# Batched attention weights times values, head by head, on one core

A Trainium2 kernel in Tile, and a series of changes to it. Each change is traced through the code, then its result is given.

The kernel works through 48 units, two for each group of four heads: Pool loads attention weights with a cast to bf16 into `abf`, and PE transposes them as fp32 words into four PSUM banks, from which VectorE and ScalarE copy them to `at`. For each group PE also spreads the rows of `v` by matmul into the layout of `vbf`, then accumulates eight matmuls per product, transposes the result back through `ot` and `px`, and ScalarE, with VectorE sharing the last unit, gathers it in the five slots of `osb`. Pool stores the first eighteen groups and SP the last six. Apart from the first load, into `v32`, the work is ordered by hand-written semaphores inside one critical section: `s_abf` and `s_second` for loads, `s_t` and `s_cp` for the transpose banks, `s_half`, `s_free` and `s_vr` raised by SP, and `s_osb`, `s_held` and `s_end` for the stores. The `s_end` count is awaited by VectorE after `tc.compile()`.

## The reference

~~~python
import numpy as np
def setup_inputs():
    batch, n_heads, seq, head_dim = 8, 12, 1024, 64
    return {
        "attn_weights": np.random.randn(batch, n_heads, seq, seq).astype(np.float32),
        "v": np.random.randn(batch, n_heads, seq, head_dim).astype(np.float32),
    }
def reference(attn_weights: np.ndarray, v: np.ndarray) -> np.ndarray:
    return np.einsum('bhqs,bhsd->bhqd', attn_weights, v).astype(np.float32)
import numpy as _np_drawn
_drawn = setup_inputs
def setup_inputs():
    _np_drawn.random.seed(5946337)
    return _drawn()
~~~

## The kernel

This version passes the check below.

~~~python
from contextlib import ExitStack
import concourse.bass as bass
import concourse.tile as tile
from concourse import bass_utils, mybir
from concourse.bass import ds, ts
from concourse._compat import with_exitstack
@with_exitstack
def kernel_body(
    ctx: ExitStack,
    tc: tile.TileContext,
    attn_weights: bass.AP,
    v: bass.AP,
    out: bass.AP,
):
    nc = tc.nc
    fp32 = mybir.dt.float32
    bf16 = mybir.dt.bfloat16
    PE, DVE, ACT = (getattr(mybir.EngineType, x) for x in ("PE", "DVE", "Activation"))
    B, H, Q, S = attn_weights.shape
    D = v.shape[-1]
    NH = B * H
    P = 128
    VH = 4
    VP = P // VH
    G = Q // VP // 2
    GH = G // 2
    HP = P // 2
    KW = S // (2 * P)
    SB = S // P
    V8 = 2 * VH
    VB = S // (P // V8) // SB
    VR = 32
    NV = NH // VH
    NU = 2 * NV
    HELD_FROM = NV - 10
    BY_SYNC = NV - 6
    NO = 8 + 2
    V_SLOT = 4
    V_AT_ONCE = 4
    V_LOADS = {2: 2, **{q: V_AT_ONCE for q in range(V_AT_ONCE, NV, V_AT_ONCE)}}
    HALVED = NU - 2
    BURSTS = {8: ((0, 8),), 16: ((8, 2), (10, 4))}
    ENDS = [2 * q + 2 for q in BURSTS] + [HALVED]
    WHOLE = [n - m for m, n in zip([0] + ENDS, ENDS)]
    def slot(q):
        return q % NO // 2
    attn_q = attn_weights.rearrange("b (hq four) (p r) s -> (b hq) (four p) (r s)", four=VH, p=VP)
    out_h = out.rearrange("b h q d -> (b h) q d")
    def out_n(q, fours):
        return out_h[ds(q * VH, fours * VH)].rearrange(
            "(n eight) (p r) d -> (eight p) n (r d)", eight=V8, p=P // V8
        )
    v_h = v.rearrange("b h q d -> (b h) q d")
    def v_n(q, fours):
        return v_h[ds(q * VH, fours * VH)].rearrange(
            "(n eight) (p r) d -> (eight p) n (r d)", eight=V8, p=P // V8
        )
    def on_dve(g):
        return g % 8 in (0, 2, 4, 5, 7)
    def count_of(g):
        return sum(on_dve(x) == on_dve(g) for x in range(g + 1))
    PER_DVE = sum(on_dve(g) for g in range(G))
    PER_ACT = G - PER_DVE
    s_end = nc.alloc_semaphore("s_end")
    sem = tc.alloc_semaphore
    sb = lambda name, shape, dt: nc.alloc_sbuf_tensor(name, shape, dt).ap()
    ident = sb("ident", [P, P], fp32)
    spread = sb("spread", [P, V8, P + VB - 1], bf16)
    abf = [sb(f"abf{i}", [P, G, S], bf16) for i in range(2)]
    at = sb("at", [P, G, KW, P, 2], bf16)
    vr = sb("vr", [P, V_AT_ONCE // 2, VB, SB * D], bf16)
    vbf = sb("vbf", [P, SB, VH, D], bf16)
    ot = sb("ot", [P, GH, P], fp32)
    osb = sb("osb", [P, NO // 2, 4 * G, D], fp32)
    v32 = osb[:, V_SLOT // 2, ds(0, 2 * G)].rearrange("p r d -> p (r d)")
    v_first = v_n(0, 2)[:, 0].rearrange("p (half x) -> p half x", half=2)
    vr_first = vr[:, 0].rearrange("p (half b) x -> p half (b x)", half=2)
    bank = [nc.alloc_psum_tensor(f"bank{i}", [P, 512], fp32).ap() for i in range(8)]
    pt = [b.rearrange("p (k j) -> p k j", k=KW) for b in bank[:4]]
    po = bank[4:6]
    px = bank[6:8]
    s_abf = [sem(f"s_abf{i}") for i in range(2)]
    s_second = {n: sem(f"s_second{n}") for n in range(HALVED, NU)}
    s_v0, s_v, s_cast = sem("s_v0"), sem("s_v"), sem("s_cast")
    s_osb = sem("s_osb")
    s_held = sem("s_held")
    s_t = {True: sem("s_t_dve"), False: sem("s_t_act")}
    s_sp, s_m = sem("s_sp"), sem("s_m")
    s_back = sem("s_back")
    s_cp = [sem(f"s_cp{g}") for g in range(G - 4)]
    s_last, s_ot, s_vbf = sem("s_last"), sem("s_ot"), sem("s_vbf")
    s_out, s_fin = sem("s_out"), sem("s_fin")
    s_const, s_vr = sem("s_const"), sem("s_vr")
    s_half, s_free = sem("s_half"), sem("s_free")
    nc.sync.dma_start(out=v32, in_=v_first[:, 0])
    with tc.tile_critical(sync_engine=mybir.EngineType.Pool, no_gpsimd_drain=True):
        pe = nc.tensor
        def transpose_g(a, g, n):
            if g >= 4:
                pe.wait_ge(s_cp[g - 4], n)
            words = a[:, g].bitcast(fp32).rearrange("p (c k) -> p k c", k=KW)
            for k in range(KW):
                last = pe.matmul(
                    out=pt[g % 4][:, k],
                    lhsT=words[:, k],
                    rhs=ident,
                    is_transpose=True,
                    start=(k == 0),
                    stop=(k == KW - 1),
                )
            last.then_inc(s_t[on_dve(g)])
        def spread_v(n, banks):
            for pair in ((0, 2), (1, 3)):
                for b in range(VB):
                    for h in pair:
                        j = n % 2 * VH + h
                        rows = ds(j * (P // V8) // VR * VR, VR)
                        last = pe.matmul(
                            out=banks[h],
                            lhsT=spread[rows, j, ds(VB - 1 - b, P)],
                            rhs=vr[rows, n // 2, b],
                            start=(b == 0),
                            stop=(b == VB - 1),
                        )
                        if b == VB - 1:
                            last.then_inc(s_sp)
        def transpose_back():
            for j0 in range(0, GH, 4):
                for j in range(4):
                    last = pe.matmul(
                        out=px[j0 // 4][:, ds(j * P, P)],
                        lhsT=ot[:, j0 + j],
                        rhs=ident,
                        is_transpose=True,
                        start=(j == 0),
                        stop=(j == 3),
                    )
                last.then_inc(s_back)
        def multiply(outs, h, half):
            n = 0
            for kw in range(KW):
                for par in range(2):
                    last = pe.matmul(
                        out=outs,
                        lhsT=vbf[:, 2 * kw + par, h],
                        rhs=at[:, ds(half * GH, GH), kw, ds(h * VP, VP), par],
                        start=(n == 0),
                        stop=(n == SB - 1),
                    )
                    n += 1
            return last
        def pe_unit(i, n, both, loaded, it):
            pe.wait_ge(*loaded)
            for g in range(G):
                if g == GH:
                    pe.wait_ge(s_half, n)
                transpose_g(abf[i], g, n)
            pe.wait_ge(s_ot, both)
            if i == 0:
                pe.wait_ge(s_vr, it)
                which = pe.snap((it - 1) % V_AT_ONCE)
                with pe.If(which > 1):
                    with pe.If(which > 2):
                        spread_v(3, po + px)
                    with pe.Else():
                        spread_v(2, po + px)
                with pe.Else():
                    with pe.If(which > 0):
                        spread_v(1, po + px)
                    with pe.Else():
                        spread_v(0, po + px)
                pe.wait_ge(s_vbf, it * 4)
            transpose_back()
            pe.wait_ge(s_last, both)
            for hp in range(2):
                for h in range(2):
                    for half in range(2):
                        outs = po[hp][ds(half * D, D), ds(h * GH * VP, GH * VP)]
                        last = multiply(outs, 2 * hp + h, half)
                last.then_inc(s_m)
        pe.wait_ge(s_const, 4)
        with nc.Fori(1, NV + 1, 1, engines=(PE,)) as it:
            loaded = pe.snap(it * 16)
            second = pe.snap(it * 2)
            first = pe.snap(second - 1)
            both = pe.snap(it * 4)
            pe_unit(0, first, pe.snap(both - 2), (s_abf[0], loaded), it)
            pe_unit(1, second, both, (s_abf[1], loaded), it)
        pe.wait_ge(s_ot, 2 * (NU + 1))
        transpose_back()
        def engine(dve):
            eng = nc.vector if dve else nc.scalar
            copy = nc.vector.tensor_copy if dve else nc.scalar.copy
            per = PER_DVE if dve else PER_ACT
            e = 0 if dve else 1
            def spread_copy(h, ps, count):
                eng.wait_ge(s_sp, count)
                copy(
                    out=vbf[:, :, h], in_=ps.rearrange("p (k d) -> p k d", k=SB)
                ).then_inc(s_vbf)
            def back_copy(rows, n, k, count):
                eng.wait_ge(s_back, count)
                for pp in range(2):
                    last = copy(
                        out=rows[ds(n // 2 % 2 * HP, HP), ds(pp * 2 * G + n % 2 * G, G)].rearrange(
                            "p (half j) d -> p j half d", half=2
                        )[:, ds(4 * k, 4)],
                        in_=px[k][ds(pp * HP, HP)].rearrange(
                            "p (j half d) -> p j half d", half=2, d=D
                        ),
                    )
                return last
            def back_copies(rows, n, count, free=None):
                if free is not None:
                    eng.wait_ge(s_free, free)
                for k in range(2):
                    last = back_copy(rows, n, k, count + k + 1)
                last.then_inc(s_out)
            def copy_g(g, count):
                eng.wait_ge(s_t[dve], count)
                ins = copy(
                    out=at[:, g].rearrange("c k j two -> c (k j two)"),
                    in_=bank[g % 4].bitcast(bf16),
                )
                if g < G - 4:
                    ins.then_inc(s_cp[g])
                elif g == (G - 1 if dve else G - 2):
                    ins.then_inc(s_last)
            def product(count):
                eng.wait_ge(s_m, count)
                copy(
                    out=ot.rearrange("c j (pp h p) -> c h j pp p", pp=2, h=VH)[:, ds(2 * e, 2)],
                    in_=po[e].rearrange("c (h j p pp) -> c h j pp p", h=2, j=GH, pp=2),
                ).then_inc(s_ot)
            mine = [g for g in range(G) if on_dve(g) == dve]
            def unit(n, base, rows, free):
                of_t, of_sp, of_back, of_m = base
                for g in mine:
                    copy_g(g, of_t + (n * per + count_of(g)))
                if n % 2 == 0:
                    spread_copy(e, po[e], of_sp + (2 * n + 2 * e + 2))
                    spread_copy(2 + e, px[e], of_sp + (2 * n + 2 * e + 2))
                if not dve:
                    back_copies(rows, (n - 1) % un, of_back + 2 * n, free)
                product(of_m + (2 * n + e + 1))
            un = 4
            with nc.Fori(1, NU // un + 1, 1, engines=(DVE if dve else ACT,)) as it:
                base = [eng.snap(it * (un * k) - un * k) for k in (per, 2, 2, 2)]
                if dve:
                    for n in range(un):
                        unit(n, base, None, None)
                else:
                    now = eng.snap((it - 1) % (NO // 2))
                    before = eng.snap((it + (NO // 2 - 2)) % (NO // 2))
                    free = eng.snap(it + 0)
                    for n, q in enumerate((before, now, now, now)):
                        rows = osb[:, ds(q, 1)].rearrange("p one r d -> p (one r) d")
                        unit(n, base, rows, free if n == 1 else None)
            k = 1 - e
            back_copy(osb[:, slot(NV - 1)], NU - 1, k, 2 * NU + k + 1).then_inc(s_fin)
        nc.vector.memset(ident, 0.0).then_inc(s_const)
        nc.vector.memset(spread, 0.0).then_inc(s_const)
        for h in range(2):
            nc.vector.memset(ot[:, :, ds(h * HP, HP)], 0.0).then_inc(s_ot)
        for half in range(2):
            part = ds(half * (SB * D * VB // 4), SB * D * VB // 4)
            last = nc.vector.tensor_copy(out=vr_first[:, 0, part], in_=v32[:, part])
        last.then_inc(s_cast)
        engine(True)
        engine(False)
        nc.scalar.wait_ge(s_held, 16 * (BY_SYNC - HELD_FROM) // 2)
        pool = nc.gpsimd
        def load_attn(n):
            pieces = [(0, G)] if n < HALVED else [(0, GH), (GH, GH)]
            for g0, gn in pieces:
                pool.dma_start(
                    out=abf[n % 2][:, ds(g0, gn)].rearrange("p g s -> p (g s)"),
                    in_=attn_q[n // 2][:, ds((n % 2 * G + g0) * S, gn * S)],
                ).then_inc(s_abf[n % 2] if g0 == 0 else s_second[n], 16)
        def load_v(q, fours):
            pool.dma_start(
                out=vr[:, ds(q % V_AT_ONCE // 2, fours // 2)].rearrange("p n b x -> p n (b x)"),
                in_=v_n(q, fours),
            ).then_inc(s_v, 16)
        def store(q, fours, eng, done, ready=None):
            eng.wait_ge(s_out, ready or 2 * (q + fours) + 1)
            at_slot = osb[:, ds(slot(q), fours // 2)].rearrange("p n r d -> p n (r d)")
            eng.dma_start(
                out=out_n(q, fours), in_=at_slot,
                **({"single_packet": True} if eng is pool and fours == 2 else {}),
            ).then_inc(done, 16)
        def store_2(q):
            store(q, 2, pool, s_held)
        load_attn(0)
        pool.dma_start(out=vr_first[:, 1], in_=v_first[:, 1]).then_inc(s_v0, 16)
        load_attn(1)
        tc.wait_critical_data_deps()
        pool.wait_ge(s_const, 2)
        pool.affine_select(
            out=ident,
            in_=ident,
            compare_op=mybir.AluOpType.not_equal,
            fill=1.0,
            base=0,
            pattern=[[-1, P]],
            channel_multiplier=1,
        ).then_inc(s_const)
        pool.wait_ge(s_const, 3)
        pool.affine_select(
            out=spread,
            in_=spread,
            compare_op=mybir.AluOpType.not_equal,
            fill=1.0,
            base=VB - 1,
            pattern=[[-P, V8], [-1, P + VB - 1]],
            channel_multiplier=VB,
        ).then_inc(s_const)
        for n in range(NU - 2):
            q, i = n // 2, n % 2
            if i == 0 and q + 1 in V_LOADS:
                pool.wait_ge(s_sp, 4 * (q + 1))
                load_v(q + 1, V_LOADS[q + 1])
            pool.wait_ge(s_t[True], (n + 1) * PER_DVE)
            load_attn(n + 2)
            if i == 0 and q in BURSTS:
                for q0, fours in BURSTS[q]:
                    store(q0, fours, pool, s_osb)
        for q in range(HELD_FROM, BY_SYNC, 2):
            store_2(q)
        pool.drain()
        nc.sync.sem_inc(s_free, NO // 2)
        nc.sync.sem_inc(s_half, WHOLE[0])
        nc.sync.wait_ge(s_cast, 1)
        nc.sync.wait_ge(s_v0, 16)
        nc.sync.sem_inc(s_vr, 2)
        for k in range(1, NV // 2):
            stored = 2 * (k - 1)
            if stored in BURSTS:
                done = list(BURSTS).index(stored)
                nc.sync.wait_ge(s_osb, 16 * sum(len(BURSTS[x]) for x in BURSTS if x <= stored))
                nc.sync.sem_inc(s_free, sum(fours for _, fours in BURSTS[stored]) // 2)
                nc.sync.sem_inc(s_half, WHOLE[done + 1])
            if 2 * k in V_LOADS:
                nc.sync.wait_ge(s_v, 16 * (1 + list(V_LOADS).index(2 * k)))
                nc.sync.sem_inc(s_vr, V_LOADS[2 * k])
        for n in range(HALVED, NU):
            nc.sync.wait_ge(s_second[n], 16)
            nc.sync.sem_inc(s_half)
        nc.sync.wait_ge(s_osb, 16 * sum(len(x) for x in BURSTS.values()))
        for q in range(BY_SYNC, NV - 2, 2):
            store(q, 2, nc.sync, s_end)
        nc.sync.wait_ge(s_fin, 2)
        store(NV - 2, 2, nc.sync, s_end, NU)
    tc.close()
    tc.compile()
    nc.vector.wait_ge(s_end, 16 * (NV - BY_SYNC) // 2)
    nc.vector.sem_clear(s_end)
_INS = ['attn_weights', 'v']
_OUTS = [((8, 12, 1024, 64), 'float32')]
def kernel(**inputs):
    import numpy as _np
    import concourse.bacc as _bacc
    import concourse.tile as _tile
    from concourse import mybir as _mybir
    from concourse.bass_utils import run_bass_kernel_spmd as _run
    nc = _bacc.Bacc("TRN2", target_bir_lowering=False, num_devices=1)
    arrays, args = {}, []
    for name in _INS:
        a = _np.ascontiguousarray(inputs[name])
        if a.dtype.kind in "iu":
            a = a.astype(_np.int64)
        arrays[f"in_{name}_dram"] = a
        args.append(nc.dram_tensor(f"in_{name}_dram", a.shape, _mybir.dt.from_np(a.dtype), kind="ExternalInput").ap())
    for i, (shape, dtype) in enumerate(_OUTS):
        dt = _mybir.dt.from_np(_np.dtype(dtype))
        args.append(nc.dram_tensor(f"out_{i}_dram", shape, dt, kind="ExternalOutput").ap())
    with _tile.TileContext(nc) as tc:
        kernel_body(tc, *args)
    r = _run(nc, [arrays], core_ids=[0])
    got = tuple(r.results[0][f"out_{i}_dram"] for i in range(len(_OUTS)))
    return got[0]
~~~

## The check

Each version is built for the chip and then run in the instruction-level simulator with its race detector on. The run must end, and the outputs must be finite and agree with the reference within bounds. A version can fail by a data race (a PSUM bank conflict among them), a semaphore race, a deadlock, NaN or inf, wrong values, a read of memory that it has not written, or a refusal by the build. The simulator fills memory that was never written with NaN and refuses most reads of bytes that still belong to an earlier tile. Tile gives a tile its slot at its first write; tiles of one tag take their slots in the order in which the code first writes them, while other ready work may be reordered; a deadlock over slots is found when the kernel is built.

## Change 1, to the kernel above

~~~diff
--- before.py
+++ after.py
@@ -178,14 +178,17 @@
                         outs = po[hp][ds(half * D, D), ds(h * GH * VP, GH * VP)]
                         last = multiply(outs, 2 * hp + h, half)
                 last.then_inc(s_m)
-        pe.wait_ge(s_const, 4)
-        with nc.Fori(1, NV + 1, 1, engines=(PE,)) as it:
-            loaded = pe.snap(it * 16)
-            second = pe.snap(it * 2)
-            first = pe.snap(second - 1)
-            both = pe.snap(it * 4)
-            pe_unit(0, first, pe.snap(both - 2), (s_abf[0], loaded), it)
-            pe_unit(1, second, both, (s_abf[1], loaded), it)
+        with nc.Fori(0, NV + 1, 1, engines=(PE,)) as it:
+            with pe.If(it > 0):
+                pe.wait_ge(s_const, 4)
+                second = pe.snap(it * 2)
+                pe_unit(
+                    0, pe.snap(second - 1), pe.snap(it * 4 - 2), (s_abf[0], pe.snap(it * 16)), it
+                )
+            with pe.If(it > 0):
+                pe_unit(
+                    1, pe.snap(it * 2), pe.snap(it * 4), (s_abf[1], pe.snap(it * 16)), it
+                )
         pe.wait_ge(s_ot, 2 * (NU + 1))
         transpose_back()
         def engine(dve):
~~~

The PE loop now starts at 0 instead of 1, and the `s_const` wait, the snapped counts and both `pe_unit` calls move inside `pe.If(it > 0)` blocks. Two things are to be checked: whether every semaphore count that `pe_unit` waits for matches its unit when `it` runs from 1 to `NV`, and whether the `s_const` wait comes before every matmul that reads `ident` or `spread`.

With `it` from 1 to 24, `pe.snap(second - 1)` gives 1, 3 up to 47 and `pe.snap(it * 4 - 2)` gives 2 up to 94; the second call gets 2 to 48 and 4 to 96. `s_cp`, `s_half`, `s_ot` and `s_last` are awaited against these, and `s_abf` against 16 to 384, so each executed count fits its unit.

`pe.wait_ge(s_const, 4)` stands ahead of the first `pe_unit` in its block, and `it` equal to 0 issues no matmul. Every matmul that reads `ident` or `spread` therefore follows that wait.

What decides is the range of the registers. `nc.Fori(0, NV + 1, 1, engines=(PE,))` bounds `it` by 0 and 24, so `second - 1` spans -1 to 47 and `it * 4 - 2` spans -2 to 94. `pe.If(it > 0)` skips the body at 0 but does not narrow that interval. The build needs a lower bound of zero for an awaited register, and in the first call `pe.wait_ge(s_half, n)` and `pe.wait_ge(s_ot, both)` have none. On a chip the guard would keep the negative values unused; the build's rule is what is broken.

Verdict: the build refuses it.

Result: the version was refused by the build.

~~~text
negative_wait: it waits on a semaphore against a negative constant, or a register that may be negative, for which a chip waits for ever: leave such a wait out: ['PE_tmp_152', 'PE_tmp_87']
loaded_wait: it waits on a semaphore against a value that is loaded from memory and that nothing bounds; a chip waits for ever on a negative one: load it with value_load(min_val=, max_val=), which asserts them, or wait against max(value, 0): ['PE_tmp_152', 'PE_tmp_87']
~~~

## Change 2, to the kernel above

~~~diff
--- before.py
+++ after.py
@@ -40,7 +40,7 @@
     V_LOADS = {2: 2, **{q: V_AT_ONCE for q in range(V_AT_ONCE, NV, V_AT_ONCE)}}
     HALVED = NU - 2
     BURSTS = {8: ((0, 8),), 16: ((8, 2), (10, 4))}
-    ENDS = [2 * q + 2 for q in BURSTS] + [HALVED]
+    ENDS = [2 * q + 2 for q in BURSTS] + [NU]
     WHOLE = [n - m for m, n in zip([0] + ENDS, ENDS)]
     def slot(q):
         return q % NO // 2
@@ -91,7 +91,7 @@
     s_last, s_ot, s_vbf = sem("s_last"), sem("s_ot"), sem("s_vbf")
     s_out, s_fin = sem("s_out"), sem("s_fin")
     s_const, s_vr = sem("s_const"), sem("s_vr")
-    s_half, s_free = sem("s_half"), sem("s_free")
+    s_go, s_half, s_free = sem("s_go"), sem("s_half"), sem("s_free")
     nc.sync.dma_start(out=v32, in_=v_first[:, 0])
     with tc.tile_critical(sync_engine=mybir.EngineType.Pool, no_gpsimd_drain=True):
         pe = nc.tensor
@@ -151,6 +151,7 @@
             return last
         def pe_unit(i, n, both, loaded, it):
             pe.wait_ge(*loaded)
+            pe.wait_ge(s_go, n)
             for g in range(G):
                 if g == GH:
                     pe.wait_ge(s_half, n)
@@ -329,7 +330,8 @@
             store_2(q)
         pool.drain()
         nc.sync.sem_inc(s_free, NO // 2)
-        nc.sync.sem_inc(s_half, WHOLE[0])
+        nc.sync.sem_inc(s_go, WHOLE[0])
+        nc.sync.sem_inc(s_half, HALVED)
         nc.sync.wait_ge(s_cast, 1)
         nc.sync.wait_ge(s_v0, 16)
         nc.sync.sem_inc(s_vr, 2)
~~~

The change adds a semaphore `s_go` that `pe_unit` waits for before each unit, makes `NU` the last of `ENDS`, and raises `s_go` by `WHOLE[0]` and `s_half` by `HALVED` at the start. Two things are to be checked: whether `s_half` still holds back the second half of the last two units until `s_second` arrives, and whether `s_go` reaches every `n` up to `NU`.

`ENDS` is now 18, 34, 48, so `WHOLE` is 18, 16, 14. SP raises `s_half` by `HALVED`, 46, and at `k` equal to 5 the line `nc.sync.sem_inc(s_half, WHOLE[done + 1])` adds 16, giving 62. Units 47 and 48 ask for 47 and 48, so `s_second` no longer holds back their second halves. That is a fault, but it lies at the end of the loop.

`s_go` has one increment, `nc.sync.sem_inc(s_go, WHOLE[0])`, worth 18. PE passes `pe.wait_ge(s_go, n)` for units 1 to 18 and stops in the tenth trip, where `n` is 19.

With no transposes of unit 19, VectorE and ScalarE wait on `s_t`, and `s_t[True]` stays at 18 times 10, 180. Pool at `n` equal to 18 waits for 190, so it never reaches 22, where `load_v` of group 12 would bring `s_v` from 48 to 64. SP waits for that 64 at `k` equal to 6. Nothing left on SP raises `s_go`, so all engines stand still long before unit 47.

Verdict: it deadlocks.

Result: the version deadlocked.

~~~text
DeadlockException: Deadlock detected!
simulate(): machine quiescent with 42 timeline(s) still parked — deadlock:
  core 0 I-1052: parked on SemWait { wait: SyncWait { sync_type: semaphore, id: 106, ant_name: Some("s_v"), wait_mode: sem_ge_imm, wait_value: Some(64), wait_reg: None }, receive_overhead_ns: 0 }
  core 0 I-649: parked on SemWait { wait: SyncWait { sync_type: semaphore, id: 110, ant_name: Some("s_t_dve"), wait_mode: sem_ge_reg, wait_value: None, wait_reg: Some("DVE_tmp_646") }, receive_overhead_ns: 7 }
  core 0 I-651: parked on DeviceAcquire { device: Engine { engine: DVE, component: WAIT_STAGE }, role: OTHER, parts: DeviceParts { mask: 65535, mode: 0 } }
  core 0 I-72: parked on DeviceAcquire { device: Engine { engine: PE, component: WAIT_STAGE }, role: OTHER, parts: DeviceParts { mask: 65535, mode: 0 } }
[cut]
~~~

## Change 3, to the kernel above

~~~diff
--- before.py
+++ after.py
@@ -62,6 +62,7 @@
     PER_DVE = sum(on_dve(g) for g in range(G))
     PER_ACT = G - PER_DVE
     s_end = nc.alloc_semaphore("s_end")
+    s_held = nc.alloc_semaphore("s_held")
     sem = tc.alloc_semaphore
     sb = lambda name, shape, dt: nc.alloc_sbuf_tensor(name, shape, dt).ap()
     ident = sb("ident", [P, P], fp32)
@@ -83,7 +84,6 @@
     s_second = {n: sem(f"s_second{n}") for n in range(HALVED, NU)}
     s_v0, s_v, s_cast = sem("s_v0"), sem("s_v"), sem("s_cast")
     s_osb = sem("s_osb")
-    s_held = sem("s_held")
     s_t = {True: sem("s_t_dve"), False: sem("s_t_act")}
     s_sp, s_m = sem("s_sp"), sem("s_m")
     s_back = sem("s_back")
@@ -268,7 +268,6 @@
         last.then_inc(s_cast)
         engine(True)
         engine(False)
-        nc.scalar.wait_ge(s_held, 16 * (BY_SYNC - HELD_FROM) // 2)
         pool = nc.gpsimd
         def load_attn(n):
             pieces = [(0, G)] if n < HALVED else [(0, GH), (GH, GH)]
@@ -353,6 +352,8 @@
         store(NV - 2, 2, nc.sync, s_end, NU)
     tc.close()
     tc.compile()
+    nc.vector.wait_ge(s_held, 16 * (BY_SYNC - HELD_FROM) // 2)
+    nc.vector.sem_clear(s_held)
     nc.vector.wait_ge(s_end, 16 * (NV - BY_SYNC) // 2)
     nc.vector.sem_clear(s_end)
 _INS = ['attn_weights', 'v']
~~~

The change allocates `s_held` with `nc.alloc_semaphore`, and replaces the ScalarE wait for it inside the critical section with a VectorE wait and clear after `tc.compile()`. Two things are to be checked: whether nothing inside the critical section or in `tc.close()` depends on the `store_2` transfers having landed, and whether the final wait on `s_held` counts every one of those transfers before the clear.

The `store_2` transfers read `osb` at `slot(14)` and `slot(16)`, slots 2 and 3. ScalarE fills slot `(it - 1) % 5` in trip `it` and in the first unit of trip `it + 1`, so these are written for groups 14 to 17 in trips 8 to 10 and would be reused from trips 13 and 14, but `nc.Fori(1, NU // un + 1, 1, ...)` ends with trip 12. `s_free` reaches 5 + 4 + 3 = 12, the 5 at the start and the rest from the two entries of `BURSTS`. The stores go to distinct heads of `out`, which nothing reads. No buffer in the critical section needs these transfers to have landed, and `s_held` no longer belongs to `tc`, so `tc.close()` does not take its count away.

`for q in range(HELD_FROM, BY_SYNC, 2)` runs for 14 and 16, two transfers of 16 increments each, 32 in all. The final wait is for `16 * (18 - 14) // 2`, also 32, which is the whole total, so it passes only with both landed. `nc.vector.sem_clear(s_held)` follows it on the same engine, with no increment left. The three SP stores make `s_end` 48, as awaited next.

Verdict: it passes the check.

Result: the version passed the check.

## Change 4, to the kernel above

~~~diff
--- before.py
+++ after.py
@@ -353,6 +353,8 @@
         store(NV - 2, 2, nc.sync, s_end, NU)
     tc.close()
     tc.compile()
+    nc.vector.wait_ge(s_held, 16 * (BY_SYNC - HELD_FROM) // 2)
+    nc.vector.sem_clear(s_held)
     nc.vector.wait_ge(s_end, 16 * (NV - BY_SYNC) // 2)
     nc.vector.sem_clear(s_end)
 _INS = ['attn_weights', 'v']
~~~

The change adds a VectorE wait for `s_held` and a clear of it after `tc.compile()`, while the ScalarE wait inside the critical section stays. Two things are to be checked: whether the ScalarE wait on `s_held` is ordered before the VectorE clear, and whether `s_held`, allocated with `tc.alloc_semaphore`, still holds the awaited count after `tc.close()`.

`nc.scalar.wait_ge(s_held, 16 * (BY_SYNC - HELD_FROM) // 2)` is issued by ScalarE inside the critical section, and asks for 32. The two `store_2` transfers give 16 each, so it passes once both have landed. The VectorE wait and clear are issued after `tc.close()` and `tc.compile()`, behind the end of the critical section on all engines, so the ScalarE wait comes before the clear.

`s_held` comes from `sem = tc.alloc_semaphore`. `tc.close()` ends the context that owns it and returns its semaphores at 0. `s_end`, which is awaited after the close, comes from `nc.alloc_semaphore` instead and is cleared by its own line.

The order of events is therefore fixed. Groups 14 to 17 are stored and `s_held` stands at 32; ScalarE passes; `tc.close()` sets the count to 0; VectorE then waits for 32. The only two transfers that increment `s_held` have already landed, and they were counted before the reset. VectorE never passes, and neither its clear nor the wait for `s_end` is reached.

Verdict: it deadlocks.

Result: the version deadlocked.

~~~text
DeadlockException: Deadlock detected!
simulate(): machine quiescent with 1 timeline(s) still parked — deadlock:
  The program has branches, so an instruction said to be still to come may never run.
  Core 0: DVE is stuck at I-1230 (ISA, kernel.py:357): s_held (Sem109) is 0 and must be >= 32. Everything found on this core that adds to it has run; PL I-1032 (DMACopy, kernel.py:288) is the last in program order.
~~~
